# A change to a kernel

A Trainium2 kernel in Tile. Each change is traced through the code before it is run; then its result is given, and at the end why.

## The inputs

From the reference program:

~~~python
D_MODEL = 1024
BATCH = 1
SEQ = 512
DEPTH = 2
N_MIXERS = 2
SB_HEADS = 16
SB_HEAD_DIM = D_MODEL // SB_HEADS
Q_BLOCK = 128
HG_EXPAND = 128
HG_HEADS = D_MODEL // HG_EXPAND
HG_KEY_DIM = HG_EXPAND
HG_VAL_DIM = D_MODEL // HG_HEADS
HG_CHUNK = 64
D_FF = 4 * D_MODEL
N_SB = (DEPTH + N_MIXERS - 1) // N_MIXERS
N_HG = DEPTH // N_MIXERS
EPS = 1e-6
kernel_name = "stick_breaking_hgrn2_hybrid"
_drawn_inputs = setup_inputs
def setup_inputs(seed: int = 0) -> dict:
    key = jax.random.key(seed)
    ks = jax.random.split(key, 12)
    d_in = D_MODEL ** -0.5
    res = (2 * DEPTH) ** -0.5
    nrm = jax.random.normal
    return {
        "x": nrm(ks[0], (BATCH, SEQ, D_MODEL), jnp.float32),
        "norm_gains": 1.0 + 0.02 * nrm(ks[1], (DEPTH, 2, D_MODEL), jnp.float32),
        "sb_w_qkv": nrm(ks[2], (N_SB, D_MODEL, 3 * D_MODEL), jnp.float32) * d_in,
        "sb_q_gain": 1.0 + 0.02 * nrm(ks[3], (N_SB, SB_HEAD_DIM), jnp.float32),
        "sb_k_gain": 1.0 + 0.02 * nrm(ks[4], (N_SB, SB_HEAD_DIM), jnp.float32),
        "sb_w_o": nrm(ks[5], (N_SB, D_MODEL, D_MODEL), jnp.float32) * d_in * res,
        "hg_w_in": nrm(ks[6], (N_HG, D_MODEL, 4 * D_MODEL), jnp.float32) * d_in,
        "hg_lb_logits": 0.5 * nrm(ks[7], (N_HG, D_MODEL), jnp.float32),
        "hg_norm_gain": 1.0 + 0.02 * nrm(ks[8], (N_HG, HG_VAL_DIM), jnp.float32),
        "hg_w_o": nrm(ks[9], (N_HG, D_MODEL, D_MODEL), jnp.float32) * d_in * res,
        "mlp_w1": nrm(ks[10], (DEPTH, D_MODEL, D_FF), jnp.float32) * d_in,
        "mlp_w2": nrm(ks[11], (DEPTH, D_FF, D_MODEL), jnp.float32) * (D_FF ** -0.5) * res,
    }
def setup_inputs(seed=0):
    import zlib
    import numpy as np
    out = dict(_drawn_inputs(seed))
    spreads = {}
    factors = {'norm_gains': 3.02, 'sb_q_gain': 8.0, 'sb_k_gain': 8.0, 'hg_norm_gain': 8.0}
    for name, (base, spread) in spreads.items():
        noise = np.random.default_rng([zlib.crc32(name.encode()), seed]).standard_normal(out[name].shape)
        drawn = base * np.exp(spread * noise) if base else spread * noise
        out[name] = __import__('jax').numpy.asarray(drawn.astype(out[name].dtype))
    for name, factor in factors.items():
        out[name] = (out[name] * factor).astype(out[name].dtype)
    return out
~~~

## The kernel

This version passes the check below. Parts that the changes do not touch are left out, as marked.

~~~python
from contextlib import ExitStack
import concourse.bass as bass
import concourse.tile as tile
from concourse import mybir
from concourse.masks import make_identity
from concourse._compat import with_exitstack
F32 = mybir.dt.float32
F32R = mybir.dt.float32r
I32 = mybir.dt.int32
U8 = mybir.dt.uint8
AF = mybir.ActivationFunctionType
ALU = mybir.AluOpType
AX = mybir.AxisListType
P = 128
D = 1024
S = 512
KT = D // P
TT = S // P
EPS = 1e-6
SLAB = 256
FF = 4 * D
SB_DH = 64
SB_SCALE = 1.0 / SB_DH**0.5
LEVELS = [(2, 1), (8, 1), (32, 0)]
OWN = {2: 20, 8: 4, 32: 0}
def level_columns(H, skip):
    return P // (4 * H), [(4 - back) * H - skip for back in (1, 2, 3)]
COST = {F32: 4.0 / 2400, F32R: 1.0 / 2400}
AHEAD = 150
WARM = 9
LAG = {
    "st": 4.96,
    "bc": 4.0,
    "n": (9.76, 5.0),
    "q": (6.37, 9.0),
    "s0": 2.11,
    "s1": 6.83,
    "s": 2.36,
    "m0": 2.02,
    "u": 1.84,
    "m": 8.82,
    "o": 2.04,
    "head": [
        ("z", 0), 0.46, ("z", 1), 2.26, ("z", 2), 1.2, ("t", 0), ("z", 3), 1.5, ("t", 1), ("a", 0),
        1.54, ("t", 2), ("a", 1), 1.58, ("t", 3), ("a", 2), 1.37, ("a", 3),
    ],
}
@with_exitstack
def trunk(
    ctx: ExitStack,
    tc: tile.TileContext,
    x: bass.AP,
    norm_gains: bass.AP,
    sb_w_qkv: bass.AP,
    sb_q_gain: bass.AP,
    sb_k_gain: bass.AP,
    sb_w_o: bass.AP,
    hg_w_in: bass.AP,
    hg_lb_logits: bass.AP,
    hg_norm_gain: bass.AP,
    hg_w_o: bass.AP,
    mlp_w1: bass.AP,
    mlp_w2: bass.AP,
    level_masks: bass.AP,
    out: bass.AP,
):
    nc = tc.nc
    PSUM = bass.MemoryType.PSUM
    cp = ctx.enter_context(tc.tile_pool(name="cp", bufs=1))
    wp = ctx.enter_context(tc.tile_pool(name="wp", bufs=2))
    ap = ctx.enter_context(tc.tile_pool(name="ap", bufs=2))
    pp = ctx.enter_context(tc.tile_pool(name="pp", bufs=2, space=PSUM))
    BUFS = {
        "P": 16, "Q": 16, "X5": 2, "R4": 4, "B": 2, "qT": 13, "sn": 2, "AT": 3, "sq": 2, "bc": 1,
        "st": 6, "mx": 2, "rx": 2, "ss": 2, "mqk": 2, "tf": 4,
    }
    PB = {"mm": 2, "z": 2, "tr": 3, "av": 1}
    def sb(tag, shape=(P, S), dt=F32, name=None):
        return ap.tile(list(shape), dt, tag=tag, bufs=BUFS[tag], name=name or tag)
    def ps(tag, shape=(P, S), name=None):
        return pp.tile(list(shape), F32, tag=tag, bufs=PB[tag], name=name or f"ps_{tag}")
    def f(t):
        return t.bitcast(F32)
    class Task:
        def __init__(self, gen, ahead=0):
            self.gen, self.ahead = gen, ahead
            self.wake, self.after, self.done = 0.0, [], False
        def ready(self, now):
            return self.wake <= now and all(t.done for t in self.after)
        def step(self, now):
            try:
                with tc.high_priority(offset=self.ahead):
                    got = next(self.gen)
            except StopIteration:
                self.done = True
                return
            self.after = got if isinstance(got, list) else []
            self.wake = now() + (got if isinstance(got, float) else 0.0)
    class Line:
        def __init__(self, width):
            self.at, self.width, self.tasks = 0.0, width, []
        def now(self):
            return self.at
        def spawn(self, gen):
            t = Task(gen, AHEAD)
            self.tasks.append(t)
            return t
        def run(self, gen):
            main = Task(gen)
            while True:
                self.tasks = [t for t in self.tasks if not t.done]
                live = self.tasks[: self.width]
                if main.done and not live:
                    return
                some = [t for t in live if t.ready(self.at)]
                if some:
                    some[0].step(self.now)
                elif not main.done and main.ready(self.at):
                    main.step(self.now)
                else:
                    later = [t.wake for t in live if t.wake > self.at]
                    assert later, "no task can go on"
                    self.at = min(later)
    line = Line(3)
    def mm(o, lhsT, rhs, start, stop, **kw):
        n = rhs.shape[-1]
        nc.tensor.matmul(o, lhsT=lhsT, rhs=rhs, start=start, stop=stop, **kw)
        line.at += COST[rhs.dtype] * max(n, 64)
    def tr(o, in_):
        nc.tensor.transpose(o, in_, ident)
        line.at += 0.108
    def blk(t, n):
        return t[:, n * P : (n + 1) * P]
    ident = cp.tile([P, P], F32, name="ident")
    make_identity(nc, ident)
    ones = cp.tile([P, P], F32, name="ones")
    nc.vector.memset(ones, 1.0)
    ones_r = cp.tile([P, P], F32R, name="ones_r")
    nc.scalar.copy(ones_r, ones)
    rows = sb("AT", (40, P), name="rows")
    nc.sync.dma_start(out=rows[0:32, :], in_=norm_gains.rearrange("l j (k p) -> (l j k) p", p=P))
    nc.sync.dma_start(out=rows[32:40, :], in_=hg_lb_logits.rearrange("a (k p) -> (a k) p", p=P))
    warm = sb("sq", (P, 1), name="warm")
    nc.scalar.activation(out=warm, in_=ones[:, 0:1], func=AF.Sigmoid)
    cols = cp.tile([P, 40], F32, name="cols")
    def gain(layer, j, kt):
        c = (layer * 2 + j) * KT + kt
        return cols[:, c : c + 1]
    masks = cp.tile([P, level_masks.shape[1] - P // 2], U8, name="masks")
    pairs = cp.tile([P, P // 2], F32, name="pairs")
    gqk = cp.tile([P, SB_DH], F32, name="gqk")
    hgain = cp.tile([P, P], F32, name="hgain")
    lb = cp.tile([P, KT], F32, name="lb")
    oml = cp.tile([P, KT], F32, name="oml")
    later = cp.tile([P, S], F32, name="later")
    before = cp.tile([P, 2 * P], F32, name="before")
    nc.vector.memset(later, 0.0)
    nc.gpsimd.affine_select(
        out=later[:, 3 * P :], in_=later[:, 3 * P :], pattern=[[-1, P]], compare_op=ALU.is_gt,
        fill=1.0, base=0, channel_multiplier=1,
    )
    nc.vector.memset(before, 1.0)
    nc.gpsimd.affine_select(
        out=before[:, P:], in_=before[:, P:], pattern=[[1, P]], compare_op=ALU.is_gt,
        fill=0.0, base=0, channel_multiplier=-1,
    )
    def late_constants():
        nc.vector.tensor_mul(gqk, gq, gk)
        masks_i = sb("R4", (P, level_masks.shape[1]), I32, name="masks_i")
        nc.gpsimd.dma_start(out=masks_i, in_=level_masks)
        nc.gpsimd.tensor_copy(pairs, masks_i[:, 0 : P // 2])
        nc.gpsimd.tensor_copy(masks, masks_i[:, P // 2 :])
        lg = cols[:, 32:40]
        e0 = sb("st", (P, 32), name="e0")[:, :KT]
        e1 = sb("st", (P, 32), name="e1")[:, :KT]
        nc.vector.tensor_sub(lb, lg, lg)
        nc.scalar.activation(out=e0, in_=lb, func=AF.Sigmoid)
        nc.scalar.activation(out=e1, in_=lb, func=AF.Sigmoid, scale=-1.0)
        nc.vector.reciprocal(out=e1, in_=e1)
        nc.vector.tensor_mul(e0, e0, e1)
        nc.vector.reciprocal(out=e1, in_=e0)
        nc.vector.tensor_mul(e0, e0, e1)
        nc.vector.tensor_sub(lb, e0, e0)
        nc.vector.tensor_scalar(
            out=oml, in0=lb, scalar1=-1.0, scalar2=1.0, op0=ALU.mult, op1=ALU.add
        )
    def rsqrt(m, n, name):
        y = sb("st", (P, 32), name=f"{name}_y")[:, :n]
        a = sb("st", (P, 32), name=f"{name}_a")[:, :n]
        nc.vector.tensor_scalar(
            out=a.bitcast(I32), in0=m.bitcast(I32), scalar1=1, scalar2=None,
            op0=ALU.logical_shift_right,
        )
        nc.vector.tensor_scalar(
            out=y.bitcast(I32), in0=a.bitcast(I32), scalar1=-1.0, scalar2=float(0x5F3759DF),
            op0=ALU.mult, op1=ALU.add,
        )
        for _ in range(3):
            nc.vector.tensor_mul(a, y, y)
            nc.vector.scalar_tensor_tensor(
                out=a, in0=a, scalar=-0.5, in1=m, op0=ALU.mult, op1=ALU.mult
            )
            nc.vector.scalar_tensor_tensor(
                out=y, in0=a, scalar=1.5, in1=y, op0=ALU.add, op1=ALU.mult
            )
        return y
    def slab_halves(spec):
        w, r0, kt, c0, nc_ = spec
        hi = wp.tile([P, kt, nc_], F32R, tag="wh", bufs=2, name="wh")
        lo = wp.tile([P, kt, nc_], F32R, tag="wl", bufs=2, name="wl")
        h = kt // 2
        def load(a):
            raw = wp.tile([P, h, nc_], F32, tag="wr", bufs=3, name="wr")
            r = r0 + a * h * P
            nc.sync.dma_start(
                out=raw, in_=w[r : r + h * P, c0 : c0 + nc_].rearrange("(k p) c -> p k c", p=P)
            )
            return raw
        def split(a, raw):
            c = slice(a * h, (a + 1) * h)
            nc.scalar.copy(hi[:, c, :], raw)
            nc.vector.tensor_tensor(out=lo[:, c, :], in0=raw, in1=f(hi[:, c, :]), op=ALU.subtract)
        return hi, lo, load, split
    class Weights:
        def __init__(self, plan):
            self.plan, self.ready = list(plan), []
        def prepare(self):
            if self.plan:
                hi, lo, load, split = slab_halves(self.plan.pop(0))
                for a in range(2):
                    split(a, load(a))
                self.ready.append((hi, lo))
        def next(self):
            if not self.ready:
                self.prepare()
            got = self.ready.pop(0)
            self.prepare()
            return got
    def full(w, r0, c0):
        return (w, r0, KT, c0, SLAB)
    def half(w, r0, c0):
        return (w, r0, KT // 2, c0, 2 * SLAB)
    plan = []
    for g in range(4):
        plan += [full(sb_w_qkv[0], 0, n * D + g * SLAB) for n in range(3)]
    def plan_project(w):
        return [half(w, r, c) for r in (0, D // 2) for c in (0, D // 2)]
    def plan_mlp(layer):
        got = []
        for q in range(FF // D):
            got += [full(mlp_w1[layer], 0, q * D + c * SLAB) for c in range(4)]
            got += [full(mlp_w2[layer], q * D, c * SLAB) for c in range(4)]
        return got
    plan += plan_project(sb_w_o[0]) + plan_mlp(0)
    for hp in range(4):
        plan += [full(hg_w_in[0], 0, n * D + hp * SLAB) for n in range(4)]
    plan += plan_project(hg_w_o[0]) + plan_mlp(1)
    weights = Weights(plan)
    def gemm_w(o, wsl, j, acts, toks=slice(0, S)):
        hi, lo = wsl
        c = slice(j * P, (j + 1) * P)
        n = len(acts)
        for k in range(n):
            ah, al = acts[k]
            mm(o, hi[:, k, c], ah[:, toks], k == 0, False)
            mm(o, hi[:, k, c], al[:, toks], False, False)
            mm(o, lo[:, k, c], ah[:, toks], False, k == n - 1)
            yield
    def gemm_x(o, wsl, tt, acts, ks=range(KT)):
        hi, lo = wsl
        c = slice(tt * P, (tt + 1) * P)
        for k in ks:
            ah, al = acts[k]
            mm(o, ah[:, c], hi[:, k, :], k == 0, False)
            mm(o, ah[:, c], lo[:, k, :], False, False)
            mm(o, al[:, c], hi[:, k, :], False, k == KT - 1)
            yield
    def act_pair(tag, name):
        return sb(tag, dt=F32R, name=f"{name}h"), sb(tag, dt=F32R, name=f"{name}l")
    def split_out(p):
        oh, ol = act_pair("Q", "o")
        nc.scalar.copy(oh, p)
        nc.vector.tensor_tensor(out=ol, in0=p, in1=f(oh), op=ALU.subtract)
        return oh, ol
    xT = [cp.tile([P, S], F32, name=f"xT{k}") for k in range(KT)]
    class Norm:
        def __init__(self, layer, j):
            self.layer, self.j = layer, j
            self.acts, self.acc = [], None
        def split(self, k, src=None):
            src = xT[k] if src is None else src
            g = gain(self.layer, self.j, k)
            hi, lo = act_pair("P", "x")
            nc.scalar.activation(out=hi, in_=src, func=AF.Copy, scale=g)
            nc.vector.scalar_tensor_tensor(
                out=lo, in0=src, scalar=g, in1=f(hi), op0=ALU.mult, op1=ALU.subtract
            )
            self.acts.append((hi, lo))
        def add(self, k):
            self.split(k)
            if self.acc is None:
                self.acc = sb("bc", name="acc")
                nc.scalar.activation(out=self.acc, in_=xT[k], func=AF.Square)
            else:
                sq = sb("sq", name="sq")
                nc.scalar.activation(out=sq, in_=xT[k], func=AF.Square)
                nc.vector.tensor_add(self.acc, self.acc, sq)
        def sums(self):
            p = ps("tr", name="ps_st")
            for t in range(TT):
                mm(p[:, t : t + 1], blk(self.acc, t), ones[:, 0:1], True, True)
            return p[:, 0:TT]
        def stats(self, sums):
            m = sb("mx", (P, TT), name="mx")
            nc.vector.tensor_scalar(
                out=m, in0=sums, scalar1=1.0 / D, scalar2=EPS, op0=ALU.mult, op1=ALU.add
            )
            y = rsqrt(m, TT, "rx")
            r = sb("rx", (P, TT), name="rx")
            nc.vector.tensor_copy(r, y)
            return m, r
        def finish(self):
            yield LAG["st"]
            sums = self.sums()
            _, self.r = self.stats(sums)
            yield LAG["bc"]
            self.R = self.spread(self.r)
        def spread(self, r):
# ... lines 329 to 334 left out
                dg = sb("sq", dt=F32R, name="dg")
# ... lines 336 to 338 left out
            R = sb("bc", name="R")
            nc.scalar.copy(R, p)
            return R
    def attention(norm):
        acts = norm.acts
        outs = [None] * KT
        heads = []
        def evac(p, t0, n, which, dst, ss, sq=None):
            d = dst[:, t0 : t0 + n, :]
            sq = sb("sq", name="sqq") if sq is None else sq
# ... lines 349 to 362 left out
        wsl, xin, raws = start["w"], start["x"], start["raws"]
        first = [ps("mm"), ps("mm"), ps("z"), ps("z")]
        with tc.manual_schedule(
            engines={mybir.EngineType.Activation, mybir.EngineType.DVE}
        ):
            for c in range(5):
# ... lines 369 to 387 left out
                if c:
                    for k in (2 * c - 2, 2 * c - 1):
                        for t in range(TT):
                            yield from gemm_x(first[t][:, :SLAB], wsl, t, acts, [k])
        dst = sb("R4", (P, TT, SLAB), name="qk")
        ss0 = sb("ss", (P, 2, 4 * TT), name="ss")
        for t in range(TT):
            if t % 2 == 0:
                sq = sb("sq", name="sqq")
            evac(first[t][:, :SLAB], t, 1, 0, dst, ss0, sq[:, (t % 2) * SLAB : (t % 2 + 1) * SLAB])
        late_constants()
        for c in range(4):
            for t in range(TT):
                junk = sb("sn", (P, SLAB), name="junk")
                nc.scalar.activation(
                    out=junk, in_=xin[c][:, t, :], func=AF.Square, accum_out=ss[:, c, t : t + 1]
                )
        sums = sb("mqk", (P, 32), name="sums")[:, :TT]
        nc.vector.tensor_reduce(
            out=sums, in_=ss.rearrange("p c t -> p t c"), op=ALU.add, axis=AX.X
        )
        mx, r = norm.stats(sums)
        em = sb("mx", (P, TT), name="em")
        nc.vector.tensor_scalar_mul(em, mx, EPS)
        for g in range(4):
            ss = sb("ss", (P, 2, 4 * TT), name="ss") if g else ss0
            qk = [] if g else [dst]
            for which in range(len(qk), 2):
                dst = sb("R4", (P, TT, SLAB), name="qk")
                qk.append(dst)
                wsl = weights.next()
                for hf in range(2):
                    p = ps("mm" if g else "tr")
                    for u in range(2):
                        yield from gemm_x(p[:, u * SLAB : (u + 1) * SLAB], wsl, 2 * hf + u, acts)
                    evac(p, 2 * hf, 2, which, dst, ss)
            m = sb("mqk", (P, 32), name="mqk")
            for which in range(2):
                nc.vector.scalar_tensor_tensor(
                    out=m[:, 16 * which : 16 * which + 16].rearrange("p (t h) -> p t h", h=4),
                    in0=ss[:, which, :].rearrange("p (t h) -> p t h", h=4), scalar=1.0 / SB_DH,
                    in1=em[:, :, None].to_broadcast([P, TT, 4]), op0=ALU.mult, op1=ALU.add,
                )
            rq = rsqrt(m, 32, "rq")
            q, k = qk
            for which in range(2):
                v = qk[which].rearrange("p t (h d) -> p (t h) d", d=SB_DH)
                nc.vector.tensor_tensor(
                    out=v, in0=v,
                    in1=rq[:, 16 * which : 16 * which + 16, None].to_broadcast([P, 16, SB_DH]),
                    op=ALU.mult,
                )
            vs = []
            for pair in range(2):
                shared = {"po": None}
                ready = line.spawn(prepare_pair(q, k, pair, shared))
                for j in range(2):
                    heads.append(line.spawn(head(ready, vs, pair, j, shared, outs, 2 * g + pair)))
            wsl = weights.next()
            V = sb("B", (P, TT, SLAB), name="V")
            for hf in range(2):
                p = ps("mm")
                for u in range(2):
                    yield from gemm_x(p[:, u * SLAB : (u + 1) * SLAB], wsl, 2 * hf + u, acts)
                for u in range(2):
                    t = 2 * hf + u
                    nc.scalar.activation(
                        out=V[:, t, :], in_=p[:, u * SLAB : (u + 1) * SLAB], func=AF.Copy,
                        scale=r[:, t : t + 1],
                    )
            vs.append(V)
        return outs, heads
    live = {"sg": 0}
    def prepare_pair(q, k, pair, shared):
        yield LAG["n"][pair]
        pk = ps("tr", name="pk")
        for t in range(TT):
            tr(blk(pk, t), k[:, t, pair * P : (pair + 1) * P])
        pq = ps("tr", name="pq")
        for t in range(TT):
            tr(blk(pq, t), q[:, t, pair * P : (pair + 1) * P])
        halves = [slice(i * SB_DH, (i + 1) * SB_DH) for i in range(2)]
        kst = [sb("qT", dt=F32R, name="kst") for _ in range(2)]
        qh = [sb("qT", dt=F32R, name="qh") for _ in range(2)]
        ql = [sb("qT", dt=F32R, name="ql") for _ in range(2)]
        for i in range(2):
            own, other = halves[i], halves[1 - i]
            nc.gpsimd.memset(f(ql[i][other, :]), 0.0)
            nc.scalar.copy(kst[i][own, :], pk[own, :])
            nc.scalar.copy(qh[i][own, :], pq[own, :])
            nc.vector.tensor_tensor(
                out=kst[i][other, :], in0=pk[own, :], in1=f(kst[i][own, :]), op=ALU.subtract
            )
            nc.vector.tensor_tensor(
                out=ql[i][own, :], in0=pq[own, :], in1=f(qh[i][own, :]), op=ALU.subtract
            )
            nc.vector.tensor_copy(qh[i][other, :], f(qh[i][own, :]))
        shared.update(k=kst, q=qh, ql=ql, at=line.at)
    def head(ready, vs, pair, j, shared, outs, slot):
        yield [ready]
        yield max(0.01, shared["at"] + LAG["q"][j] - line.at)
        kst, qh, ql = shared["k"][j], shared["q"][j], shared["ql"][j]
        hc = (2 * pair + j) * SB_DH
        while live["sg"] >= BUFS["X5"]:
            yield 0.2
        live["sg"] += 1
        sg_all = sb("X5", (P, 10 * P), name="sg")
        A = [sg_all[:, T * (T + 1) // 2 * P : (T + 1) * (T + 2) // 2 * P] for T in range(TT)]
        def z_of(T):
            W = (T + 1) * P
            N = max(W, 2 * P)
            z = ps("z", name="z")
            mm(z[:, :N], blk(qh, T), kst[:, :N], True, False)
            mm(z[:, :N], blk(ql, T), kst[:, :N], False, True)
            sg = A[T]
            sn = sb("sn", name="sn")
            nc.scalar.activation(out=sn[:, :W], in_=z[:, :W], func=AF.Sigmoid, scale=-SB_SCALE)
            nc.scalar.activation(out=sg, in_=z[:, :W], func=AF.Sigmoid, scale=SB_SCALE)
            rev = sn[:, :W][:, ::-1]
            nc.vector.tensor_tensor_scan(
                out=rev, data0=rev, data1=later[:, S - W :][:, ::-1], initial=1.0,
                op0=ALU.mult, op1=ALU.max,
            )
            nc.vector.tensor_tensor(
                out=sg[:, : W - 1], in0=sg[:, : W - 1], in1=sn[:, 1:W], op=ALU.mult
            )
        at = [None] * TT
        def turn(T):
            W = (T + 1) * P
            p = ps("tr", name="pa")
            for b in range(T + 1):
                tr(blk(p, b), blk(A[T], b))
            at[T] = sb("AT", name="at")
            lead = W - P if T > 1 else 0
            if lead:
                nc.scalar.copy(at[T][:, :lead], p[:, :lead])
            nc.vector.tensor_mul(at[T][:, lead:W], p[:, lead:W], before[:, 2 * P - (W - lead) :])
        def apply(T):
            if shared["po"] is None:
                shared["po"] = ps("av", name="po")
            o = blk(shared["po"], T)[j * SB_DH : (j + 1) * SB_DH, :]
            for b in range(T + 1):
                mm(o, vs[0][:, b, hc : hc + SB_DH], blk(at[T], b), b == 0, b == T)
        for step in LAG["head"]:
            if isinstance(step, float):
                yield step
            else:
                kind, T = step
                while kind == "a" and not vs:
                    yield 0.5
                {"z": z_of, "t": turn, "a": apply}[kind](T)
                if step == ("t", TT - 1):
                    live["sg"] -= 1
        if j == 1:
            outs[slot] = split_out(shared["po"])
    def project(outs, tasks, norm):
        h = KT // 2
        for part in range(2):
            yield tasks[part]
            for c in range(2):
                wsl = weights.next()
                for j in range(4):
                    m = 4 * c + j
                    p = ps("mm")
                    yield from gemm_w(p, wsl, j, outs[part * h : (part + 1) * h])
                    nc.vector.tensor_add(xT[m], xT[m], p)
                    if part:
                        norm.add(m)
    def two(wsl, acts):
        got = [ps("z"), ps("z")]
        for j in range(2):
            yield from gemm_w(got[j], wsl, j, acts)
        return got
    def mlp(norm, after=None):
        last = after is None
        task = line.spawn(norm.finish())
        rounds = FF // D
        for q in range(rounds):
            hid = []
            for c in range(4):
                wsl = weights.next()
                if q + c == 0:
                    early = yield from two(wsl, norm.acts)
                    yield [task]
                for j in range(2):
                    if q + c == 0:
                        p = early[j]
                    else:
                        p = ps("mm")
                        yield from gemm_w(p, wsl, j, norm.acts)
                    u = sb("qT", name="u")
                    nc.vector.scalar_tensor_tensor(
                        out=u, in0=p, scalar=0.0, in1=norm.R, op0=ALU.max, op1=ALU.mult
                    )
                    a = sb("sn", name="a")
                    nc.scalar.activation(out=a, in_=u, func=AF.Square)
                    hh, hl = act_pair("Q", "h")
                    nc.vector.tensor_copy(hh, a)
                    nc.vector.tensor_tensor(out=hl, in0=a, in1=f(hh), op=ALU.subtract)
                    hid.append((hh, hl))
            for c in range(4):
                wsl = weights.next()
                for j in range(2):
                    m = 2 * c + j
                    p = ps("mm")
                    if last and q == rounds - 1 and m == KT - 1:
                        for h in (0, 2):
                            toks = slice(h * P, (h + 2) * P)
                            yield from gemm_w(p[:, toks], wsl, j, hid, toks)
                            nc.vector.tensor_add(xT[m][:, toks], xT[m][:, toks], p[:, toks])
                            line.spawn(store(m, h, 2))
                            p = ps("mm")
# ... lines 600 to 607 left out
    def hgrn(norm):
        task = line.spawn(norm.finish())
        acts = norm.acts
        outs = [None] * KT
        mixes = []
        for hp in range(4):
# ... lines 614 to 623 left out
                    p = ps("mm")
                    yield from gemm_w(p, wsl, j, acts)
                qr = sb("qT", name="qr")
                nc.vector.tensor_mul(qr, p, norm.R)
                s = sb("sn", name="sq_")
# ... lines 629 to 634 left out
                p = ps("mm")
                yield from gemm_w(p, wsl, j, acts)
                fr = sb("qT", name="fr")
# ... lines 638 to 643 left out
                kk = sb("qT", name="kk")
# ... lines 645 to 650 left out
            V = sb("B", (P, TT, SLAB), name="Vh")
            G = sb("R4", (P, TT, SLAB), name="G")
# ... lines 653 to 655 left out
                    p = ps("mm")
# ... lines 657 to 671 left out
    def halves(t, H):
        v = t.rearrange("p (n two h) -> p n two h", two=2, h=H)
        return v[:, :, 0, :], v[:, :, 1, :]
    def take_turns(heads, start):
        yield start
        todo = [(0, scores(heads[0]))]
# ... lines 678 to 681 left out
        turn = 1
# ... lines 683 to 690 left out
    def scores(head):
        q, f_, k = head
        sc = sb("qT", name="sc")
        X = sb("R4", (P, TT, SLAB), name="X")
        even, odd = halves(q, 1)
        e = sb("sn", (P, S // 2), name="e")
        nc.vector.tensor_mul(e[:, :, None], even, halves(k, 1)[0])
        eh, el = [t[:, i * S // 2 : (i + 1) * S // 2] for t in [sb("sn", dt=F32R, name="e2")] for i in range(2)]
        nc.scalar.copy(eh, e)
        nc.vector.tensor_tensor(out=el, in0=e, in1=f(eh), op=ALU.subtract)
        tots, room = {1: f_}, sb("qT", name="tot")
        at, H = 0, 1
# ... lines 703 to 709 left out
        def step_k(H):
            k0, _ = halves(k, H)
            _, t1 = halves(tots[H], 1)
            nc.gpsimd.tensor_tensor(
                out=k0, in0=k0, in1=t1.to_broadcast([P, S // (2 * H), H]), op=ALU.mult
            )
        def step_q(H):
            _, q1 = halves(q, H)
            t0, _ = halves(tots[H], 1)
            nc.vector.tensor_tensor(
                out=q1, in0=q1, in1=t0.to_broadcast([P, S // (2 * H), H]), op=ALU.mult
            )
        def products(at, w):
            got = []
            for i in range(2):
                p = ps("z", name="ps_s")[:, : 2 * w].rearrange("p (b w) -> p b w", w=w)
                for b in range(2):
                    mm(p[:, b, :], blk(k, 2 * i + b), X[:, 2 * i + b, at : at + w], True, True)
                got.append(p)
            return got
        def two_blocks(i):
            return sc[:, 2 * i * P : 2 * (i + 1) * P]
        def keep(o, mask, data):
            g, w = o.shape[2:]
            nc.vector.copy_predicated(
                out=o,
                mask=mask.rearrange("p (g w) -> p g w", g=g)[:, None].to_broadcast([P, 2, g, w]),
                data=data.rearrange("p b (g w) -> p b g w", g=g),
            )
        def fours(H, skip):
            g, (wa, wb, wc) = level_columns(H, skip)
            at = OWN[H] + P // H
            A, B, C = [
# ... lines 743 to 760 left out
        for H in OWN:
# ... lines 762 to 781 left out
        for n, (H, skip) in enumerate(LEVELS):
# ... lines 783 to 791 left out
            for i, p in enumerate(ready):
                o = two_blocks(i).rearrange("p (b n h) -> p b n h", b=2, h=H)[:, :, :, H - 1]
                if n == 0:
                    nc.vector.tensor_tensor(
                        out=o, in0=p[:, :, :own],
                        in1=pairs[:, None, :].to_broadcast([P, 2, own]), op=ALU.mult,
                    )
                else:
                    keep(o[:, :, None, :], masks[:, m0 : m0 + own], p[:, :, :own])
                m = m0 + (own if n else 0)
                at = own
                o = two_blocks(i).rearrange("p (b g w) -> p b g w", b=2, g=g)
                for back, w in enumerate(widths, 1):
                    keep(
                        o[:, :, :, back * H : back * H + w], masks[:, m : m + g * w],
                        p[:, :, at : at + g * w],
                    )
                    m, at = m + g * w, at + g * w
            m0 = m
        tot = tots[P]
        yield
        kt = ps("tr", name="kt")
        for b in range(TT - 1):
            tr(blk(kt, b), blk(k, b))
        kd = sb("sn", name="kd")
        nc.scalar.copy(kd[:, : 3 * P], kt[:, : 3 * P])
        head.append((sc, kd, tot, q))
    def mix(sc, task, V, G, j, outs, slot):
        yield [task]
        yield LAG["m0"]
        s0, kd, tot, q = sc[3]
        c = slice(j * P, (j + 1) * P)
        p = ps("z", name="ps_u")
        for b in range(TT - 1):
            mm(blk(p, b), blk(kd, b), V[:, b, c], True, True)
        state = sb("X5", (P, 3 * P), name="state")
        nc.scalar.copy(blk(state, 0), blk(p, 0))
        for b in range(1, TT - 1):
            nc.vector.scalar_tensor_tensor(
                out=blk(state, b), in0=blk(state, b - 1), scalar=tot[:, b : b + 1], in1=blk(p, b),
                op0=ALU.mult, op1=ALU.add,
            )
        yield LAG["u"]
        po = ps("tr" if j else "av", name="po_h")
        for T in range(TT):
            mm(blk(po, T), blk(s0, T), V[:, T, c], True, T == 0)
            if T:
                mm(blk(po, T), blk(q, T), blk(state, T - 1), False, True)
        sq = sb("sq", name="sqo")
        nc.scalar.activation(out=sq, in_=po, func=AF.Square)
        m = sb("mqk", (P, 32), name="mo")[:, :TT]
        nc.vector.tensor_reduce(
            out=m, in_=sq.rearrange("p (t v) -> p t v", v=P), op=ALU.add, axis=AX.X
        )
        nc.vector.tensor_scalar(
            out=m, in0=m, scalar1=1.0 / P, scalar2=EPS, op0=ALU.mult, op1=ALU.add
        )
        ro = rsqrt(m, TT, "ro")
        og = sb("AT", name="og")
        for T in range(TT):
            nc.vector.scalar_tensor_tensor(
                out=blk(og, T), in0=blk(po, T), scalar=ro[:, T : T + 1], in1=G[:, T, c],
                op0=ALU.mult, op1=ALU.mult,
            )
        yield LAG["m"]
        pt = ps("tr", name="pt")
        for T in range(TT):
            tr(blk(pt, T), blk(og, T))
        outs[slot] = split_out(pt)
    def store(m, t0, n):
        yield LAG["o"]
        p = ps("tr", name="ps_o")
        for t in range(n):
            tr(blk(p, t), blk(xT[m], t0 + t))
        o = sb("AT", name="o")
        nc.scalar.copy(o[:, : n * P], p[:, : n * P])
        nc.sync.dma_start(
            out=out[0, t0 * P : (t0 + n) * P, m * P : (m + 1) * P].rearrange(
                "(t p) c -> p t c", p=P
            ),
            in_=o[:, : n * P].rearrange("p (t c) -> p t c", c=P),
        )
    def trunk_steps():
        outs, heads = yield from attention(Norm(0, 0))
        norm = Norm(0, 1)
        yield from project(outs, [heads[:8], heads[8:]], norm)
        nxt = Norm(1, 0)
        yield from mlp(norm, nxt.add)
        line.width = 3
        outs, mixes = yield from hgrn(nxt)
        norm = Norm(1, 1)
        yield from project(outs, [mixes[:4], mixes[4:]], norm)
        yield from mlp(norm)
    w0, r0, _, c0, _ = weights.plan.pop(0)
    start = {
        "w": [wp.tile([P, KT, SLAB], F32R, tag=t, bufs=2, name=t) for t in ("wh", "wl")],
        "raws": [wp.tile([P, KT // 2, SLAB], F32, tag="wr", bufs=3, name="wr") for _ in range(2)],
        "x": [sb("R4", (P, TT, SLAB), name="xin") for _ in range(4)],
    }
    for c in range(4):
        for j in range(2):
            k = 2 * c + j
            nc.sync.dma_start(
                out=start["x"][c][:, :, j * P : (j + 1) * P],
                in_=x[0, :, k * P : (k + 1) * P].rearrange("(t p) c -> p t c", p=P),
            )
            if j == 0:
                i = 2 * (c % 2)
                nc.sync.dma_start(
                    out=start["raws"][c // 2][:, i : i + 2, :],
                    in_=w0[r0 + 2 * c * P : r0 + 2 * (c + 1) * P, c0 : c0 + SLAB].rearrange(
                        "(k p) c -> p k c", p=P
                    ),
                )
    gq = sb("AT", (P, SB_DH), name="gq")
    gk = sb("AT", (P, SB_DH), name="gk")
    nc.sync.dma_start(out=gq, in_=sb_q_gain.to_broadcast([P, SB_DH]))
    nc.sync.dma_start(out=gk, in_=sb_k_gain.to_broadcast([P, SB_DH]))
    nc.sync.dma_start(out=hgain, in_=hg_norm_gain.to_broadcast([P, P]))
    with tc.manual_schedule(engines={mybir.EngineType.PE}):
        p = ps("av", name="ps_w")
        for _ in range(WARM):
            mm(p[:, 0:P], ones, ones, True, True)
        prow = ps("tr")
        nc.tensor.transpose(prow[:, 0:40], rows, ident[0:40, 0:40])
        nc.vector.tensor_copy(cols, prow[:, 0:40])
        line.run(trunk_steps())
_INS = [
    "x", "norm_gains", "sb_w_qkv", "sb_q_gain", "sb_k_gain", "sb_w_o", "hg_w_in",
    "hg_lb_logits", "hg_norm_gain", "hg_w_o", "mlp_w1", "mlp_w2",
]
_OUTS = [((1, S, D), "float32")]
def _level_masks():
    import numpy as np
    s, t = np.arange(P)[:, None], np.arange(P)[None, :]
    got = []
    for H, skip in LEVELS:
        got.append((s // H == t // H)[:, H - 1 :: H])
        for back in (1, 2, 3):
            near = (s // (4 * H) == t // (4 * H)) & (s // H == t // H - back)
            at = np.arange(P) % (4 * H)
            got.append(near[:, (at >= back * H) & (at < 4 * H - skip)])
    return np.ascontiguousarray(np.concatenate(got, 1).astype(np.int32))
def kernel(**inputs):
    import numpy as _np
    import concourse.bacc as _bacc
    import concourse.tile as _tile
    from concourse import mybir as _mybir
    from concourse.bass_utils import run_bass_kernel_spmd as _run
    nc = _bacc.Bacc("TRN2", target_bir_lowering=False, num_devices=1)
    arrays, args = {}, []
    given = {n: _np.ascontiguousarray(inputs[n]) for n in _INS}
    given["level_masks"] = _level_masks()
    for name, a in given.items():
        arrays[f"in_{name}_dram"] = a
        args.append(nc.dram_tensor(f"in_{name}_dram", a.shape, _mybir.dt.from_np(a.dtype), kind="ExternalInput").ap())
    for i, (shape, dtype) in enumerate(_OUTS):
        dt = _mybir.dt.from_np(_np.dtype(dtype))
        args.append(nc.dram_tensor(f"out_{i}_dram", shape, dt, kind="ExternalOutput").ap())
    with _tile.TileContext(nc) as tc:
# ... lines 952 to 956 left out
~~~

## The check

Each version is built for the chip and then run in the instruction-level simulator with its race detector on. The run must end, and the outputs must be finite and agree with the reference within bounds. A version can fail by a data race, a semaphore race, a deadlock, NaN or inf, wrong values, a read of memory that it has not written, or a refusal by the build. The simulator fills memory that was never written with NaN and refuses most reads of bytes that still belong to an earlier tile. Tile gives a tile its slot at its first write; tiles of one tag take their slots in the order in which the code first writes them, while other ready work may be reordered; a deadlock over slots is found when the kernel is built.

## Change 1, to the kernel above

~~~diff
--- before.py
+++ after.py
@@ -41,8 +41,8 @@
     "m": 8.82,
     "o": 2.04,
     "head": [
-        ("z", 0), 0.46, ("z", 1), 2.26, ("z", 2), 1.2, ("t", 0), ("z", 3), 1.5, ("t", 1), ("a", 0),
-        1.54, ("t", 2), ("a", 1), 1.58, ("t", 3), ("a", 2), 1.37, ("a", 3),
+        ("z", 0), 0.46, ("z", 1), 2.26, ("z", 2), 1.2, ("t", 0), ("z", 3), 1.5, ("t", 1),
+        1.6, ("t", 2), ("a", 0), 1.8, ("t", 3), 2.2, ("a", 1),
     ],
 }
 @with_exitstack
@@ -68,15 +68,17 @@
     PSUM = bass.MemoryType.PSUM
     cp = ctx.enter_context(tc.tile_pool(name="cp", bufs=1))
     wp = ctx.enter_context(tc.tile_pool(name="wp", bufs=2))
+    gp = ctx.enter_context(tc.tile_pool(name="gp", bufs=16))
     ap = ctx.enter_context(tc.tile_pool(name="ap", bufs=2))
     pp = ctx.enter_context(tc.tile_pool(name="pp", bufs=2, space=PSUM))
     BUFS = {
-        "P": 16, "Q": 16, "X5": 2, "R4": 4, "B": 2, "qT": 13, "sn": 2, "AT": 3, "sq": 2, "bc": 1,
+        "P": 16, "Q": 16, "X5": 2, "R4": 4, "B": 2, "qT": 13, "sn": 2, "sq": 2, "bc": 1, "H5": 2,
         "st": 6, "mx": 2, "rx": 2, "ss": 2, "mqk": 2, "tf": 4,
     }
     PB = {"mm": 2, "z": 2, "tr": 3, "av": 1}
     def sb(tag, shape=(P, S), dt=F32, name=None):
-        return ap.tile(list(shape), dt, tag=tag, bufs=BUFS[tag], name=name or tag)
+        pool = gp if tag in "PQ" else ap
+        return pool.tile(list(shape), dt, tag=tag, bufs=BUFS[tag], name=name or tag)
     def ps(tag, shape=(P, S), name=None):
         return pp.tile(list(shape), F32, tag=tag, bufs=PB[tag], name=name or f"ps_{tag}")
     def f(t):
@@ -137,7 +139,7 @@
     nc.vector.memset(ones, 1.0)
     ones_r = cp.tile([P, P], F32R, name="ones_r")
     nc.scalar.copy(ones_r, ones)
-    rows = sb("AT", (40, P), name="rows")
+    rows = sb("H5", (40, P), name="rows")
     nc.sync.dma_start(out=rows[0:32, :], in_=norm_gains.rearrange("l j (k p) -> (l j k) p", p=P))
     nc.sync.dma_start(out=rows[32:40, :], in_=hg_lb_logits.rearrange("a (k p) -> (a k) p", p=P))
     warm = sb("sq", (P, 1), name="warm")
@@ -153,19 +155,13 @@
     lb = cp.tile([P, KT], F32, name="lb")
     oml = cp.tile([P, KT], F32, name="oml")
     later = cp.tile([P, S], F32, name="later")
-    before = cp.tile([P, 2 * P], F32, name="before")
     nc.vector.memset(later, 0.0)
     nc.gpsimd.affine_select(
         out=later[:, 3 * P :], in_=later[:, 3 * P :], pattern=[[-1, P]], compare_op=ALU.is_gt,
         fill=1.0, base=0, channel_multiplier=1,
     )
-    nc.vector.memset(before, 1.0)
-    nc.gpsimd.affine_select(
-        out=before[:, P:], in_=before[:, P:], pattern=[[1, P]], compare_op=ALU.is_gt,
-        fill=0.0, base=0, channel_multiplier=-1,
-    )
     def late_constants():
-        nc.vector.tensor_mul(gqk, gq, gk)
+        nc.vector.tensor_mul(gqk, gq[:, 0, :], gq[:, 1, :])
         masks_i = sb("R4", (P, level_masks.shape[1]), I32, name="masks_i")
         nc.gpsimd.dma_start(out=masks_i, in_=level_masks)
         nc.gpsimd.tensor_copy(pairs, masks_i[:, 0 : P // 2])
@@ -210,7 +206,7 @@
         lo = wp.tile([P, kt, nc_], F32R, tag="wl", bufs=2, name="wl")
         h = kt // 2
         def load(a):
-            raw = wp.tile([P, h, nc_], F32, tag="wr", bufs=3, name="wr")
+            raw = wp.tile([P, h, nc_], F32, tag="wr", bufs=2, name="wr")
             r = r0 + a * h * P
             nc.sync.dma_start(
                 out=raw, in_=w[r : r + h * P, c0 : c0 + nc_].rearrange("(k p) c -> p k c", p=P)
@@ -437,27 +433,33 @@
                     in1=rq[:, 16 * which : 16 * which + 16, None].to_broadcast([P, 16, SB_DH]),
                     op=ALU.mult,
                 )
-            vs = []
+            vs, older = [], heads[-4:]
             for pair in range(2):
-                shared = {"po": None}
+                shared = {}
                 ready = line.spawn(prepare_pair(q, k, pair, shared))
                 for j in range(2):
                     heads.append(line.spawn(head(ready, vs, pair, j, shared, outs, 2 * g + pair)))
             wsl = weights.next()
-            V = sb("B", (P, TT, SLAB), name="V")
+            yield older
+            V = []
             for hf in range(2):
                 p = ps("mm")
                 for u in range(2):
                     yield from gemm_x(p[:, u * SLAB : (u + 1) * SLAB], wsl, 2 * hf + u, acts)
+                v = sb("B", (P, 2, 4, 2, SB_DH), dt=F32R, name="V")
                 for u in range(2):
                     t = 2 * hf + u
-                    nc.scalar.activation(
-                        out=V[:, t, :], in_=p[:, u * SLAB : (u + 1) * SLAB], func=AF.Copy,
-                        scale=r[:, t : t + 1],
+                    src = p[:, u * SLAB : (u + 1) * SLAB].rearrange("p (h d) -> p h d", d=SB_DH)
+                    vh, vl = v[:, u, :, 0, :], v[:, u, :, 1, :]
+                    nc.scalar.activation(out=vh, in_=src, func=AF.Copy, scale=r[:, t : t + 1])
+                    nc.vector.scalar_tensor_tensor(
+                        out=vl, in0=src, scalar=r[:, t : t + 1], in1=f(vh), op0=ALU.mult,
+                        op1=ALU.subtract,
                     )
+                V.append(v)
             vs.append(V)
         return outs, heads
-    live = {"sg": 0}
+    live = {"sg": 0, "at": 0}
     def prepare_pair(q, k, pair, shared):
         yield LAG["n"][pair]
         pk = ps("tr", name="pk")
@@ -487,7 +489,7 @@
         yield [ready]
         yield max(0.01, shared["at"] + LAG["q"][j] - line.at)
         kst, qh, ql = shared["k"][j], shared["q"][j], shared["ql"][j]
-        hc = (2 * pair + j) * SB_DH
+        own, other = [slice(i * SB_DH, (i + 1) * SB_DH) for i in (j, 1 - j)]
         while live["sg"] >= BUFS["X5"]:
             yield 0.2
         live["sg"] += 1
@@ -508,26 +510,48 @@
                 out=rev, data0=rev, data1=later[:, S - W :][:, ::-1], initial=1.0,
                 op0=ALU.mult, op1=ALU.max,
             )
+            nc.gpsimd.affine_select(
+                out=sg[:, W - P :], in_=sg[:, W - P :], pattern=[[-1, P]], compare_op=ALU.is_gt,
+                fill=0.0, base=0, channel_multiplier=1,
+            )
             nc.vector.tensor_tensor(
                 out=sg[:, : W - 1], in0=sg[:, : W - 1], in1=sn[:, 1:W], op=ALU.mult
             )
-        at = [None] * TT
+        at = []
+        def of(t, T):
+            v = t[:, : 8 * P] if T > 1 else t[:, 6 * P :]
+            v = v.rearrange("p (b two q) -> p b two q", two=2, q=P)
+            return v[:, : T + 1, (T + 1) % 2, :] if T else v[:, 1:, 0, :]
         def turn(T):
             W = (T + 1) * P
             p = ps("tr", name="pa")
             for b in range(T + 1):
                 tr(blk(p, b), blk(A[T], b))
-            at[T] = sb("AT", name="at")
-            lead = W - P if T > 1 else 0
-            if lead:
-                nc.scalar.copy(at[T][:, :lead], p[:, :lead])
-            nc.vector.tensor_mul(at[T][:, lead:W], p[:, lead:W], before[:, 2 * P - (W - lead) :])
-        def apply(T):
-            if shared["po"] is None:
+            if not at:
+                at.extend(sb("H5", (P, 10 * P), dt=F32R, name=n) for n in ("ath", "atl"))
+            ah, al = [of(t, T) for t in at]
+            src = p[:, :W].rearrange("p (b q) -> p b q", q=P)
+            nc.scalar.copy(ah, src)
+            nc.vector.tensor_tensor(out=al, in0=src, in1=f(ah), op=ALU.subtract)
+        def apply(half):
+            if not half:
                 shared["po"] = ps("av", name="po")
-            o = blk(shared["po"], T)[j * SB_DH : (j + 1) * SB_DH, :]
-            for b in range(T + 1):
-                mm(o, vs[0][:, b, hc : hc + SB_DH], blk(at[T], b), b == 0, b == T)
+            n, first, to = ((4, 0, 0) if half else (2, 7 * P, 2 * P))
+            for b in range(n):
+                w = P if b == n - 1 else 2 * P
+                for i, t in enumerate(at):
+                    mm(
+                        shared["po"][:, to : to + w], vs[0][b // 2][:, b % 2, 2 * pair + j],
+                        t[:, first + 2 * b * P : first + 2 * b * P + w], b + i == 0, b == n - 1 and i == 1,
+                    )
+        def gather():
+            if j == 0:
+                shared["sum"] = sb("qT", name="sum")
+            po, to = [
+                t.rearrange("p (t q) -> p t q", q=P) for t in (shared["po"], shared["sum"])
+            ]
+            nc.scalar.copy(to[own], po[other][:, ::-1, :])
+            nc.vector.tensor_tensor(out=to[own], in0=po[own][:, ::-1, :], in1=to[own], op=ALU.add)
         for step in LAG["head"]:
             if isinstance(step, float):
                 yield step
@@ -535,11 +559,15 @@
                 kind, T = step
                 while kind == "a" and not vs:
                     yield 0.5
+                while step == ("t", 0) and live["at"]:
+                    yield 0.2
+                live["at"] += (step == ("t", 0)) - (step == ("a", 1))
                 {"z": z_of, "t": turn, "a": apply}[kind](T)
                 if step == ("t", TT - 1):
                     live["sg"] -= 1
+        gather()
         if j == 1:
-            outs[slot] = split_out(shared["po"])
+            outs[slot] = split_out(shared["sum"])
     def project(outs, tasks, norm):
         h = KT // 2
         for part in range(2):
@@ -847,7 +875,7 @@
             out=m, in0=m, scalar1=1.0 / P, scalar2=EPS, op0=ALU.mult, op1=ALU.add
         )
         ro = rsqrt(m, TT, "ro")
-        og = sb("AT", name="og")
+        og = sb("H5", name="og")
         for T in range(TT):
             nc.vector.scalar_tensor_tensor(
                 out=blk(og, T), in0=blk(po, T), scalar=ro[:, T : T + 1], in1=G[:, T, c],
@@ -863,7 +891,7 @@
         p = ps("tr", name="ps_o")
         for t in range(n):
             tr(blk(p, t), blk(xT[m], t0 + t))
-        o = sb("AT", name="o")
+        o = sb("H5", name="o")
         nc.scalar.copy(o[:, : n * P], p[:, : n * P])
         nc.sync.dma_start(
             out=out[0, t0 * P : (t0 + n) * P, m * P : (m + 1) * P].rearrange(
@@ -885,7 +913,7 @@
     w0, r0, _, c0, _ = weights.plan.pop(0)
     start = {
         "w": [wp.tile([P, KT, SLAB], F32R, tag=t, bufs=2, name=t) for t in ("wh", "wl")],
-        "raws": [wp.tile([P, KT // 2, SLAB], F32, tag="wr", bufs=3, name="wr") for _ in range(2)],
+        "raws": [wp.tile([P, KT // 2, SLAB], F32, tag="wr", bufs=2, name="wr") for _ in range(2)],
         "x": [sb("R4", (P, TT, SLAB), name="xin") for _ in range(4)],
     }
     for c in range(4):
@@ -903,10 +931,9 @@
                         "(k p) c -> p k c", p=P
                     ),
                 )
-    gq = sb("AT", (P, SB_DH), name="gq")
-    gk = sb("AT", (P, SB_DH), name="gk")
-    nc.sync.dma_start(out=gq, in_=sb_q_gain.to_broadcast([P, SB_DH]))
-    nc.sync.dma_start(out=gk, in_=sb_k_gain.to_broadcast([P, SB_DH]))
+    gq = sb("H5", (P, 2, SB_DH), name="gq")
+    nc.sync.dma_start(out=gq[:, 0, :], in_=sb_q_gain.to_broadcast([P, SB_DH]))
+    nc.sync.dma_start(out=gq[:, 1, :], in_=sb_k_gain.to_broadcast([P, SB_DH]))
     nc.sync.dma_start(out=hgain, in_=hg_norm_gain.to_broadcast([P, P]))
     with tc.manual_schedule(engines={mybir.EngineType.PE}):
         p = ps("av", name="ps_w")
~~~

### Trace

1. The hunks.
- LAG["head"]: t0, t1, t2, a0, t3, a1; `apply` now takes a half.
- New pool `gp` for tags "P", "Q"; tag "AT" (3 slots) replaced by "H5" (2 slots).
- `rows`, `gq` (merged with `gk`), `og`, `o` move to "H5".
- `before` and its memset and select removed.
- "wr" goes from 3 to 2 slots, in both places.
- attention: `older`, `yield older`; V becomes two F32R hi/lo tiles of tag "B".
- `z_of`: GpSimd `affine_select` on the diagonal block of `sg`.
- `turn`: `ath`, `atl` of (P, 1280) F32R, views from `of`.
- `apply`: one `ps("av")` per head, F32R matmuls; new `gather`, tile `sum` of tag "qT"; counter live["at"].

2. Space. H5 is 2×5120 B against AT 3×2048 B: +4096. `before`: −1024. "wr": one slot of 4096 B less. V tile 2·4·2·64·4 = 4096 B, equal to the former "B" size. Net −1024 B. `tag in "PQ"` is a substring test; only "P" and "Q" match among the tags. PSUM stays 2+2+3+1 = 8 banks.

3. Can `yield older` make the task line stop? `older = heads[-4:]` is evaluated before the new heads are appended, so it names group g−1. For g = 0 it is empty. For g ≥ 1 the older heads stand earlier in `line.tasks`, and their `vs` is already filled, so they finish. If the main task waits while the three live tasks all wait on `after` lists: heads wait on `ready`, which stands before them in the list and is live first. The assert is not reached. Within a group, heads polling for `vs` yield floats, and the main task steps meanwhile. A head holding live["at"] waits only on `vs`; it took "sg" earlier and releases it at t3 after a0. The others poll. No stall forms.

4. Tag "B", two slots, two V tiles per group. Group g's first write comes after the older heads are fully traced, so all readers of the earlier V precede it in program order. TensorE order: older `apply` matmuls, then `gemm_x`. Closed by `yield older`.

5. Tag "H5", two slots. `rows` and `gq` hold both at the start. `rows` is freed by the `prow` transpose, `gq` by `late_constants`, both traced before any `turn`. Each head takes both slots at t0 and its last read is a1; live["at"] drops just before `apply(1)`, with no yield between, so the next head's t0 follows it. In `mix`, `og` lives across `yield LAG["m"]`; line width is 3. Can three `og` be live? A third `og` write would wait on VectorE for the `pt` transposes of the first, traced later on TensorE under the manual PE order. Those transposes could sit behind matmuls that need VectorE work queued after the blocked write. VectorE is outside that manual schedule, and ready work may be reordered. The spawn pattern lies in `hgrn` and `take_turns`, partly left out; `mix` tasks each wait on a scores task and share the width of 3. This remains an open possibility, not a shown fault. `store` writes and sends `o` without a yield.

6. "wr" with two slots: `split(a, load(a))` alternates load and split, each raw freed by its split. The two start raws fill both slots; their split is in left-out lines of `attention`, traced before `weights.next()`. Slower at most.

7. Layout from `of`. T=0: view of columns 768–1279, b=1, two=0: columns 1024–1151. T=1: same view, two=0, b=0,1: columns 768–895 and 1024–1151. So T=0's block and T=1's block b=1 both land on columns 1024–1151? For T=1, `(T + 1) % 2` = 0, view start 6P: b=0 is 6P..7P, b=1 is 8P..9P. For T=0, `v[:, 1:, 0, :]` is 8P..9P. They coincide.

8. Recheck against T=2, 3. T=2: two=1, b=0..2: blocks 1, 3, 5. T=3: two=0, b=0..3: blocks 0, 2, 4, 6. `apply(1)`: n=4, first=0, b=0..2 read blocks (0,1), (2,3), (4,5), b=3 reads block 6; output columns 0–127 are T=3, 128–255 T=2. Correct, and t3 overwrites block 6 after a0.

9. `apply(0)`: n=2, first=7P, to=2P. b=0 reads blocks 7 and 8 (width 256), b=1 reads block 9 (width 128). The intended layout is block 7 = T1 b0, block 8 = T0 b0, block 9 = T1 b1, giving output blocks T1, T0 for the reversal in `gather`. T=0 at block 8 matches. T=1 would need two=1 in the view from 6P. But `(1 + 1) % 2` = 0 gives blocks 6 and 8. Writers before a0: t0 block 8; t1 blocks 6, 8; t2 blocks 1, 3, 5. Blocks 7 and 9 of `ath` and `atl` have no writer at any step, t3 included.

10. What does the first a0 read? `ath[:, 896:1152]`, bytes 3584–4607 per partition. Block 7 is bytes 3584–4095. The slots were earlier held by `rows` (512 B on 40 partitions) and `gq` (512 B), so those bytes were never written by anyone. The simulator fills such memory with NaN and refuses bytes that belong to an earlier tile. For head 0 the bytes are unwritten: a read of unwritten memory, which either is refused or yields NaN in `po` block 2, hence in `sum`, `outs[0]` and onward. For later heads blocks 7 and 9 also stay unwritten, since no head writes them. The bytes belonged to no earlier tile's extent, so the stale-tile refusal may not apply, and NaN would show at the matmul. Either way a failure is certain.

11. Build legality, met earlier. Matmul weights `vs[0][..][:, b % 2, head]` are (128, 2, 64) contiguous F32R, 128 columns. Moving and stationary both F32R, written by ScalarE and VectorE under F32R names. `vl` and `al` take one PSUM input each. In `gather`, `nc.scalar.copy(to[own], po[other]...)` shifts 64 partitions, start 0 or 64; the add has one PSUM input and one SBUF input, both starting at `own`. The reversal is on a later dimension with a step of −128 elements, within the row. The `affine_select` works on SBUF only. No refusal is shown.

12. PSUM flags. `apply(0)` starts at columns 256–511; `apply(1)` starts again in the same bank. The Trainium skill, "PSUM — Partial Sum Buffer", says a start clears bits and leaves data, and the first group is finished, so its data stay. `gather` adds the hi and lo partition halves. The mask keeps p − col > 0, strictly earlier keys, and zeroes column W−1. Sound.

13. Weighing. The certain fault is step 9–10: T=1 writes blocks 6 and 8 while `apply(0)` reads 7, 8, 9, with 7 and 9 never written. The H5 deadlock of step 5 would come at build time but is only possible. The fault's nature is a read of never-written SBUF by the first `apply(0)` matmul; NaN is the alternative label. The forecast is failure by that read.

Verdict before the run: it reads memory that it has not written, or goes out of bounds (chance of passing: 3 in 100).

### Result

The version read memory that it had not written, or went out of bounds.

~~~text
RuntimeError: Attempt to read data for sbuf tensor ath_896 (id: 128) accessed memory that's partially uninitialized
~~~

## Trying a fix

Steps 9 and 10 found it. The message names `ath`, and "partially" fits `apply(0)`'s first read, where block 8 is written and block 7 is not. The suffix 896 belongs to the tile's name, so its match with 7*128 proves nothing. `atl` shares `of` and its slip.

~~~diff
--- before.py
+++ after.py
@@ -522,5 +522,5 @@
             v = t[:, : 8 * P] if T > 1 else t[:, 6 * P :]
             v = v.rearrange("p (b two q) -> p b two q", two=2, q=P)
-            return v[:, : T + 1, (T + 1) % 2, :] if T else v[:, 1:, 0, :]
+            return v[:, : T + 1, 1 if T < TT - 1 else 0, :] if T else v[:, 1:, 0, :]
         def turn(T):
             W = (T + 1) * P
~~~

With T=1 on blocks 7 and 9, T=0 stays on 8, T=2 on 1, 3, 5 and T=3 on 0, 2, 4, 6: ten blocks, each written once, before the `apply` that reads it. No space changes. The run got past the build, so the feared H5 slot deadlock did not occur. What remains is a value fault or race that the stopped run hid; the reversal in `gather` and the mask agree with this layout. Chance of passing: 90 in 100.

The patched version passed the check.

The first run stopped at a read that takes in the unwritten block 7, so it did not report block 9 or the overwritten block 8; those two are read off the code. The pass shows no further fault that the check finds; the patched version was not run on a chip. The patch cures the fault by putting T=1 on the blocks that `apply(0)` reads. It adds no order and gives up no part of the change.

## Why change 1 failed

The rule: every byte that a matmul reads of its operands needs an earlier writer in that tile, and the last write before its read must leave the value that the read is meant for. The check's own text gives the first half, and right values need the second: LAG["head"] runs t0 before t1 and t1 before a0, so T=1's write to block 8 stood at the read.

Before the change each T had its own tile: `turn` wrote `at[T]` up to column W, and `apply` read the same T + 1 blocks, so no packed layout had to match a second set of offsets.

A chip would be harmed (not run): T=1's output would come from stale bytes, and T=0's from T=1's weights in block 8.

The trace in hindsight. Step 9 decided it, with step 7's overlap; their block numbers hold on recount.

One clause of step 10 is false for later heads: "The bytes belonged to no earlier tile's extent". Each earlier `ath` or `atl` spans 5120 B of its slot and covers bytes 3584–4095; the clause holds for head 0.

The result settles step 10's doubt: the read was refused, not carried on as NaN. The version built and ran, so the slot deadlock left open in step 5 did not form, and step 11's operands were accepted. The message bears out the forecast of step 13, and the pass of the patched version bears out step 12 on what lay behind the refused read. Steps 5 and 6 rested in part on left-out lines of `hgrn`, `take_turns` and `attention`.

To carry over. When several writers fill one packed tile through computed views and an instruction reads it by separate offset arithmetic, list the blocks written for every index, special cases included, and set them against the blocks read. Look for both unwritten blocks and blocks written twice before the read.
